# A change to a kernel

A Trainium2 kernel in raw Bass. Each change is traced through the code before it is run; then its result is given, and at the end why.

## The inputs

From the reference program:

~~~python
D_MODEL = 1024
BATCH = 1
SEQ = 2048
DEPTH = 2
CHUNK = 64
D_MIX = D_MODEL
HEAD_DIM = 64
ATT_WIDTH = D_MIX // 2
ATT_HEADS = ATT_WIDTH // HEAD_DIM
ATT_KV_HEADS = ATT_HEADS // 4
ATT_GROUP = ATT_HEADS // ATT_KV_HEADS
KV_WIDTH = ATT_KV_HEADS * HEAD_DIM
WINDOW = 128
WINDOW_CHUNKS = WINDOW // CHUNK
POOL_WIDTH = D_MIX // 4
POOL_WINDOWS = (2, 4, 8, 16)
POOL_GROUPS = len(POOL_WINDOWS)
POOL_GROUP_DIM = POOL_WIDTH // POOL_GROUPS
RET_WIDTH = D_MIX // 4
RET_HEADS = RET_WIDTH // HEAD_DIM
ROPE_BASE = 10000.0
IN_SIZES = (ATT_WIDTH, KV_WIDTH, KV_WIDTH, POOL_WIDTH, RET_WIDTH, RET_WIDTH, RET_WIDTH, RET_WIDTH)
D_IN = sum(IN_SIZES)
IN_SPLITS = [int(s) for s in np.cumsum(IN_SIZES)[:-1]]
N_EXPERTS = 32
N_EXPERT_GROUPS = 8
EXPERTS_PER_GROUP = N_EXPERTS // N_EXPERT_GROUPS
TOP_K = 2
D_EXPERT = D_MODEL // 2
EPS = 1e-6
kernel_name = "hybrid_swa_pool_retention_grouped_moe"
_drawn_inputs = setup_inputs
def setup_inputs(seed: int = 0) -> dict:
    key = jax.random.key(seed)
    ks = jax.random.split(key, 16)
    f32 = jnp.float32
    n = lambda k, shape, sc: jax.random.normal(k, shape, f32) * sc
    return {
        "x": n(ks[0], (BATCH, SEQ, D_MODEL), 1.0),
        "norm_mix": 1.0 + n(ks[1], (DEPTH, D_MODEL), 0.1),
        "w_in": n(ks[2], (DEPTH, D_MODEL, D_IN), D_MODEL ** -0.5),
        "q_norm": 1.0 + n(ks[3], (DEPTH, HEAD_DIM), 0.1),
        "k_norm": 1.0 + n(ks[4], (DEPTH, HEAD_DIM), 0.1),
        "sinks": n(ks[5], (DEPTH, ATT_HEADS), 0.5),
        "pool_w": n(ks[6], (DEPTH, POOL_GROUPS, POOL_GROUP_DIM, POOL_GROUP_DIM), POOL_GROUP_DIM ** -0.5),
        "pool_scale": 1.0 + n(ks[7], (DEPTH, POOL_WIDTH), 0.1),
        "w_out": n(ks[8], (DEPTH, D_MIX, D_MODEL), 0.5 * D_MIX ** -0.5),
        "norm_ffn": 1.0 + n(ks[9], (DEPTH, D_MODEL), 0.1),
        "router_w": n(ks[10], (D_MODEL, N_EXPERTS), D_MODEL ** -0.5),
        "router_b": n(ks[11], (N_EXPERTS,), 0.01),
        "w_gate": n(ks[12], (DEPTH, N_EXPERTS, D_MODEL, D_EXPERT), D_MODEL ** -0.5),
        "w_up": n(ks[13], (DEPTH, N_EXPERTS, D_MODEL, D_EXPERT), D_MODEL ** -0.5),
        "w_down": n(ks[14], (DEPTH, N_EXPERTS, D_EXPERT, D_MODEL), 0.5 * D_EXPERT ** -0.5),
    }
def setup_inputs(seed=0):
    import zlib
    import numpy as np
    out = dict(_drawn_inputs(seed))
    spreads = {}
    factors = {'sinks': 6.636}
    for name, (base, spread) in spreads.items():
        noise = np.random.default_rng([zlib.crc32(name.encode()), seed]).standard_normal(out[name].shape)
        drawn = base * np.exp(spread * noise) if base else spread * noise
        out[name] = __import__('jax').numpy.asarray(drawn.astype(out[name].dtype))
    for name, factor in factors.items():
        out[name] = (out[name] * factor).astype(out[name].dtype)
    return out
~~~

## The kernel

This version passes the check below. Parts that the changes do not touch are left out, as marked.

~~~python
from contextlib import ExitStack
import numpy as np
import concourse.bass as bass
from concourse import mybir
P = 128
SEQ, D, DEPTH = 2048, 1024, 2
TILES = SEQ // P
DC = D // P
DIN = 2048
HD = 64
QW, KVW, UW, RW = 512, 128, 256, 256
Q0, K0, V0 = 0, QW, QW + KVW
# ... lines 13 to 15 left out
NE, DE = 32, 512
FC = DE // P
NT = 168
WIDTHS = (NT,) * 6 + (160,) * 2 + (155,) * 2 + (150,) * 3 + (140,) * 3 + (135,) * 8 + (P,) * 8
# ... lines 20 to 25 left out
PIECE = D // 4
# ... lines 27 to 94 left out
def small_parameters(norm_mix, norm_ffn, q_norm, k_norm, sinks, pool_w, pool_scale, router_w, router_b):
    both = lambda a: np.concatenate([a, a], 1)[:, :, None]
# ... lines 97 to 103 left out
    router = np.broadcast_to(by_quarters(router_w, 0).reshape(1, P, DC * NE), (DEPTH, P, DC * NE))
# ... lines 105 to 108 left out
def program(nc, x, small, w_in, w_out, w_gate, w_up, w_down, consts_d, rot_d, pads_d, out):
# ... lines 110 to 112 left out
    with ExitStack() as ctx:
        def sb(name, cols, dt=F32):
# ... lines 115 to 117 left out
        bank = [ctx.enter_context(nc.psum_tensor(f"bank{i}", [P, 512], F32)) for i in range(8)]
        bA, bB, bC, bD, bE, bF, bIP0, bIP1 = bank
        bIP = [bIP0, bIP1]
        cst = sb("cst", NCONST)
        def const(name, p0=0, p1=P):
            at, n = CONSTS[name]
            return cst[p0:p1, at:at + n]
        ident, before, ones, causal = (const(n) for n in ("ident", "before", "ones", "causal"))
        wts = sb("wts", 24576)
        win = wts[:, 0:16384].rearrange("p (n d c) -> p n d c", n=4, d=DC)
        wout = wts[:, 16384:24576].rearrange("p (d c) -> p d c", d=DC)
# ... lines 129 to 134 left out
        rw = par[:, 284:540].rearrange("p (d e) -> p d e", d=DC)
# ... lines 136 to 145 left out
        stat = sb("stat", 64)
# ... lines 147 to 157 left out
        xr = [part("mix", D) for _ in range(2)]
        hq, hT = part("mix", D), part("mix", D).rearrange("p (d n) -> p d n", d=DC)
        proj = [part("mix", DIN) for _ in range(2)]
        h2n, h2T = part("mix", D), part("mix", D).rearrange("p (d n) -> p d n", d=DC)
# ... lines 162 to 173 left out
        dT = [part("mix", 256).rearrange("p (j n) -> p j n", j=2) for _ in range(2)]
# ... lines 175 to 177 left out
        logits4 = part("mix", P)
# ... lines 179 to 182 left out
        squares = part("mix", 512).bitcast(mybir.dt.bfloat16)
        eg, sg = part("mix", 256), part("mix", 256)
        mixT = part("mix", D).rearrange("p (d n) -> p d n", d=DC)
# ... lines 186 to 198 left out
        par_full, wout_full = sem("par_full"), sem("wout_full")
        win_scaled = sem("win_scaled")
        win_full = [sem(f"win_full{n}") for n in range(4)]
        xr_full, rt_full = ([sem(f"{n}_full{b}") for b in range(2)] for n in ("xr", "rt"))
        xf_full, xq_full = sem("xf_full"), sem("xq_full")
        x_stored, h_stored, table_clear = sem("x_stored"), sem("h_stored"), sem("table_clear")
# ... lines 205 to 210 left out
        sumsq_f, rf_ready, hT_ready = sem("sumsq_f"), sem("rf_ready"), sem("hT_ready")
        proj_psum, proj_ready = sem("proj_psum"), sem("proj_ready")
# ... lines 213 to 215 left out
        inner_ready, pe_h2T, h2T_ready, pe_router = sem("inner_ready"), sem("pe_h2T"), sem("h2T_ready"), sem("pe_router")
# ... lines 217 to 219 left out
        pe_rfb, rfb_ready, pool_ready = sem("pe_rfb"), sem("rfb_ready"), sem("pool_ready")
        pe_ycT, ycT_ready, pe_pv, attn_ready = sem("pe_ycT"), sem("ycT_ready"), sem("pe_pv"), sem("attn_ready")
        vw_ready = sem("vw_ready")
        pe_oproj, x_new = sem("pe_oproj"), sem("x_new")
        hq_full, pe_parts, h2T_half, r2_ready, sumsq_2, h2n_ready = sem("hq_full"), sem("pe_parts"), sem("h2T_half"), sem("r2_ready"), sem("sumsq_2"), sem("h2n_ready")
        parts_read, exp_router, picks_ready, pe_rank = sem("parts_read"), sem("exp_router"), sem("picks_ready"), sem("pe_rank")
        rank_read = sem("rank_read")
# ... lines 227 to 255 left out
        def wait_alone(e, s, value):
            e.wait_ge(s, value)
            e.sem_inc(passed, 1)
# ... lines 259 to 261 left out
        def has_next(s):
            return not isinstance(s, int) or s < TILES - 1
# ... lines 264 to 266 left out
        def half_count(l, s, b):
            if isinstance(s, int):
                return l * (TILES // 2 * 16) + (s // 2 + 1) * 16
            return l * (TILES // 2 * 16) + s * 8 + (16 if b == 0 else 8)
# ... lines 271 to 273 left out
        def rows(t):
            return bass.ds(t * P, P)
        @block.sync
        def _(e):
# ... lines 278 to 280 left out
            with e.Fori(0, DEPTH) as l:
                h0 = e.snap(halves)
                def load_x(dst, full, t):
                    with e.If(l == 0):
                        e.dma_start(dst, x[rows(t), :]).then_inc(full, 16)
                    with e.Else():
                        e.dma_start(dst, out[rows(t), :]).then_inc(full, 16)
                def load_par():
                    e.dma_start(par[:, :], small[bass.ds(l, 1)].rearrange("o p n -> p (o n)")).then_inc(par_full, 16)
                def load_pieces(t):
                    with e.If(l == 0):
                        for a in range(4):
                            e.dma_start(xq[32 * a:32 * a + 32, :].rearrange("p (g c) -> p g c", g=4),
                                        x[rows(t), PIECE * a:PIECE * a + PIECE].rearrange("(g s) c -> s g c", g=4)).then_inc(xq_full, 16)
                    with e.Else():
                        for a in range(4):
                            e.dma_start(xq[32 * a:32 * a + 32, :].rearrange("p (g c) -> p g c", g=4),
                                        out[rows(t), PIECE * a:PIECE * a + PIECE].rearrange("(g s) c -> s g c", g=4)).then_inc(xq_full, 16)
# ... lines 299 to 312 left out
                def rest():
                    e.dma_start(win[:, 3], w_in[bass.ds(l, 1), :, 1536:2048].rearrange(
                        "o (p d) c -> p (o d) c", p=P)).then_inc(win_full[3], 16)
                    e.dma_start(wout[:, :, :], w_out[bass.ds(l, 1)].rearrange(
                        "o (d p) c -> p (o d) c", p=P)).then_inc(wout_full, 16)
                    with e.If(l == 0):
                        wait_alone(e, x_adds, 1)
                        for k in range(PADS // P):
                            e.dma_start(hrows[SEQ + k * P:SEQ + (k + 1) * P, :], h2n).then_inc(pad_rows, 16)
# ... lines 322 to 335 stand in the diff
                        e.dma_start(rt[b].rearrange("p n h d -> p (n h d)"), rot_d[rows(s), :]).then_inc(rt_full[b], 16)
                        if has_next(s):
                            wait_alone(e, sumsq_f, t0 + 1)
                            load_x(xf, xf_full, s + 1)
                            wait_alone(e, hT_ready, t0 + 1)
                            load_pieces(s + 1)
                        if tail:
                            wait_alone(e, x_stored, (t0 - 1) * 16)
# ... lines 344 to 358 stand in the diff
                            src = w[bass.ds(l, 1), bass.ds(i, 1), :, :].rearrange("o u (p d) f -> p (o u d) f", d=DC)
                            e.dma_start(wexp[:, b, g, k * 2048:(k + 1) * 2048].rearrange("p (d f) -> p d f", d=4),
                                        src[:, 4 * g:4 * g + 4, :]).then_inc(w_full[g][b], 16)
                    if n is not None:
                        wait_alone(e, down_done, n + 1)
                    for k in range(2):
                        src = w_down[bass.ds(l, 1), bass.ds(i, 1), k * 256:(k + 1) * 256, :]
                        e.dma_start(wexp[:, b, 2, k * 2048:(k + 1) * 2048].rearrange("p (f c) -> p f c", f=2),
                                    src.rearrange("o u (f p) c -> p (o u f) c", p=P)).then_inc(w_full[2][b], 16)
# ... lines 368 to 376 left out
                wait_alone(e, slots_written, (l + 1) * TILES * 32)
# ... lines 378 to 403 left out
            e.wait_ge(x_stored, DEPTH * TILES * 16)
            e.wait_ge(h_stored, DEPTH * TILES * 16)
# ... lines 406 to 408 left out
        def _(e):
# ... lines 410 to 425 left out
            with e.Fori(0, DEPTH) as l:
                def step(s, b, front, back, tail):
# ... lines 428 to 434 left out
                    if front:
                        wait_alone(e, proj_ready, t0 * 4 + 3)
                        wait_alone(e, rt_full[b], half_count(l, s, b))
# ... lines 438 to 480 left out
                        e.tensor_tensor(dT[b], dT[b], uT[:, :, 16:], ALU.subtract).then_inc(pool_ready, 1)
# ... lines 482 to 494 left out
                wait_alone(e, h_stored, (l + 1) * TILES * 16)
                wait_alone(e, x_stored, (l + 1) * TILES * 16)
                e.wait_ge(pad_rows, PADS // P * 32)
                with e.Fori(0, R):
# ... lines 499 to 510 left out
                    def gather(i, b, w):
# ... lines 512 to 514 left out
                        wait_alone(e, tab_full[i % 4], (turn * tables_to(NE - 4 + i % 4) + tables_to(i)) * 64)
# ... lines 516 to 521 left out
                    def add(i, b, w):
# ... lines 523 to 525 left out
                        for g in range(GROUPS[i]):
                            wait_alone(e, y_scaled, turn * TURN_GROUPS + groups_to(i) + g + 1)
                            e.indirect_dma_start(opieces, bass.IndirectOffsetOnAxis(
                                ap=piece[:, i, g:g + 1].bitcast(U32), axis=0), ysb[b][:, g * PIECE:(g + 1) * PIECE], None,
                                compute_op=ALU.add).then_inc(added, 16)
# ... lines 531 to 542 left out
        def _(e):
# ... lines 544 to 548 left out
            with e.Fori(0, DEPTH) as l:
                e.wait_ge(par_full, (l + 1) * 16)
                def sumsq_front(s, b):
                    e.wait_ge(xf_full, (l * TILES + s + 1) * 16)
                    a(squares, xf, ACT.Square, accum_out=stat[:, 0:1]).then_inc(sumsq_f, 1)
# ... lines 554 to 570 left out
                def step(s, b, front, back, tail):
                    t0 = l * TILES + s
                    o = 1 - b
                    if back:
# ... lines 575 to 580 left out
                        e.wait_ge(proj_ready, t0 * 4)
                        a(eg, proj[o][:, RG0:RG0 + RW], ACT.Exp, scale=-1.0).then_inc(exp_gate, 1)
                    if front:
# ... lines 584 to 587 left out
                        e.wait_ge(proj_psum, t0 * 4 + 1)
                        a(proj[b][:, 0:512], bIP0[:, :], ACT.Copy, scale=rf[b]).then_inc(proj_ready, 1)
                        if isinstance(s, int) and s == 1:
                            folded(0)
                    if back:
# ... lines 593 to 598 left out
                        a(stat[:, 40:48], stat[:, 32:40], ACT.Exp).then_inc(exp_done, 1)
                    if front:
                        e.wait_ge(proj_psum, t0 * 4 + 2)
                        if not isinstance(s, int) or s > 0:
                            e.wait_ge(pool_ready, t0)
                        a(raw_uT.rearrange("p j n -> p (j n)"), bIP1[:, 256:512], ACT.Copy)
# ... lines 605 to 624 stand in the diff
                        e.wait_ge(pe_rfb, t0 + 1)
                        a(rfb, bA[:, 384:512], ACT.Copy).then_inc(rfb_ready, 1)
                        e.wait_ge(proj_psum, t0 * 4 + 3)
                        a(proj[b][:, 1024:1536], bIP0[:, :], ACT.Copy, scale=rf[b]).then_inc(proj_ready, 1)
                    if back:
                        e.wait_ge(pe_pT, t0)
                        for k in range(2):
                            a(prT[:, k].rearrange("p g n -> p (g n)"), (bC, bD)[k][:, :], ACT.Copy)
                        e.drain().then_inc(pT_ready, 1)
                    if front:
                        e.wait_ge(proj_psum, t0 * 4 + 4)
                        a(proj[b][:, 1536:2048], bIP1[:, :], ACT.Copy, scale=rf[b]).then_inc(proj_ready, 1)
# ... lines 637 to 644 stand in the diff
                    h = e.snap(halves)
                    turn = e.snap(turns)
                    w0 = WIDTHS[0]
# ... lines 648 to 651 left out
                    def y_scale(i, b):
# ... lines 653 to 655 left out
                        for g in range(GROUPS[i]):
                            y = ysb[b][:, g * PIECE:(g + 1) * PIECE]
                            a(y, y, ACT.Copy, scale=tab[:, i, g, 1:2].bitcast(F32)).then_inc(y_scaled, 1)
# ... lines 659 to 673 left out
        def _(e):
            v = nc.vector
            e.nop().then_inc(rank_read, 1)
# ... lines 677 to 702 left out
            def norm_front(l, s, b):
                e.wait_ge(sumsq_f, l * TILES + s + 1)
# ... lines 705 to 707 left out
            with e.Fori(0, DEPTH) as l:
# ... lines 709 to 715 left out
                def hT_of(s):
                    e.wait_ge(xq_full, (l * TILES + s + 1) * 64)
                    v.transpose(hT.rearrange("p d (g n) -> p g d n", g=4), xq)
                    e.drain().then_inc(hT_ready, 1)
# ... lines 720 to 722 left out
                def norm_2(s, o):
                    t0 = l * TILES + s
                    e.wait_ge(sumsq_2, t0)
                    rstd(stat[:, 5:6], stat[:, 4:5], D)
                    v.tensor_scalar(stat[:, 1:2], stat[:, 5:6], -1.0, None, ALU.mult).then_inc(r2_ready, 1)
                    if isinstance(s, int) and s == 1:
                        e.wait_ge(pad_rows, PADS // P * 32)
# ... lines 730 to 741 stand in the diff
                            v.tensor_tensor(iT.rearrange("p (j a) n -> p a j n", a=2)[:, k],
                                            (bE, bF)[k][:, 0:256].rearrange("p (j n) -> p j n", j=2),
# ... lines 744 to 753 left out
                        v.tensor_tensor(stat[:, 8:16], stat[:, 8:16], sink, ALU.max)
                        e.drain()
# ... lines 756 to 770 stand in the diff
                        v.tensor_scalar(eg, eg, 1.0, None, ALU.add)
                        e.drain()
# ... lines 773 to 778 left out
                        v.reciprocal(stat[:, 24:32], stat[:, 24:32])
                        e.drain()
                        v.tensor_tensor(pr.rearrange("p a g n -> p (a g) n"), pr.rearrange("p a g n -> p (a g) n"),
# ... lines 782 to 787 stand in the diff
                        e.drain().then_inc(kvd_read, 1)
                        v.tensor_tensor(state[b], kv, bc(const("gamma").unsqueeze(2), [P, 2, HD]), ALU.mult)
                        e.wait_ge(ysq_ready, t0)
                        v.tensor_reduce(stat[:, 48:52], ysq.rearrange("p a j e -> p (a j) e"), X, ALU.add)
                        e.drain()
                        rstd(stat[:, 48:52], stat[:, 48:52], HD)
                        for k in range(2):
# ... lines 795 to 805 stand in the diff
                        e.drain()
                        v.tensor_reduce(stat[:, 52:62], sq.rearrange("p (h d) -> p h d", h=10), X, ALU.add)
                        e.drain()
                        rstd(stat[:, 52:62], stat[:, 52:62], HD)
                        v.tensor_tensor(qn.rearrange("p (h d) -> p h d", h=8), proj[b][:, 0:512].rearrange("p (h d) -> p h d", h=8),
                                        bc(stat[:, 52:60].unsqueeze(2), [P, 8, HD]), ALU.mult)
                        for k in range(2):
                            v.tensor_tensor(kn.rearrange("p (g k d) -> p g k d", g=2, k=2)[:, :, k],
                                            proj[b][:, 512:640].rearrange("p (h d) -> p h d", h=2),
                                            bc(stat[:, 60:62].unsqueeze(2), [P, 2, HD]), ALU.mult)
                        e.drain().then_inc(qk_ready, 1)
# ... lines 817 to 835 stand in the diff
                    v.tensor_reduce(top, vals, X, ALU.max)
                    e.drain()
# ... lines 838 to 843 left out
                def route(l, s, b):
                    e.wait_ge(exp_router, l * TILES + s - 1)
                    v.tensor_scalar(es, es, 1.0, None, ALU.add)
                    e.drain()
                    v.reciprocal(sc, es)
                    e.drain()
                    v.tensor_tensor(bi, sc, rb, ALU.add)
                    e.drain()
                    of4 = bi.rearrange("p (g k) -> p g k", g=8)
                    other, own = bc(of4.unsqueeze(2), [P, 8, 4, 4]), bc(of4.unsqueeze(3), [P, 8, 4, 4])
                    b4 = bi.rearrange("p (g k j) -> p g k j", g=8, k=2)
                    v.tensor_tensor(g2, b4[:, :, :, 0], b4[:, :, :, 1], ALU.max)
                    v.tensor_tensor(g2n, b4[:, :, :, 0], b4[:, :, :, 1], ALU.min)
                    v.tensor_tensor(rivals[:, :, :, 4:8], other, own, ALU.is_equal)
                    e.drain()
                    v.tensor_tensor(g8[0], g2[:, :, 0], g2[:, :, 1], ALU.max)
                    v.tensor_tensor(g8[1], g2[:, :, 0], g2[:, :, 1], ALU.min)
                    v.tensor_tensor(g8[2], g2n[:, :, 0], g2n[:, :, 1], ALU.max)
                    v.tensor_tensor(rivals[:, :, :, 0:4], other, own, ALU.is_gt)
                    e.drain()
                    v.tensor_tensor(g8[1], g8[1], g8[2], ALU.max)
                    v.tensor_tensor(rivals[:, :, :, 4:8], rivals[:, :, :, 4:8],
                                    bc(const("ahead").rearrange("p (j k) -> p j k", j=4).unsqueeze(1), [P, 8, 4, 4]), ALU.mult)
                    e.drain()
                    v.tensor_tensor(g8[0], g8[0], g8[1], ALU.add)
                    v.tensor_reduce(losses, rivals.rearrange("p g j k -> p (g j) k"), X, ALU.add)
                    e.drain()
                    first_of(g8[0], 8, stat[:, 2:3], g8[3], const("rev8"))
                    hot = bc(g8[3].unsqueeze(2), [P, 8, 4])
                    by_group = lambda t: t.rearrange("p (g k) -> p g k", g=8)
                    v.scalar_tensor_tensor(out=by_group(pick), in0=by_group(losses), scalar=2.0, in1=hot,
                                           op0=ALU.is_lt, op1=ALU.mult).then_inc(picks_ready, 1)
                    for k, oh in enumerate((oh1, oh2)):
                        v.scalar_tensor_tensor(out=by_group(oh), in0=by_group(losses), scalar=float(k), in1=hot,
                                               op0=ALU.is_equal, op1=ALU.mult)
                    e.drain()
                    v.tensor_tensor_reduce(junk, oh1, sc, 1.0, 0.0, ALU.mult, ALU.add, stat[:, 6:7])
                    e.drain()
                    v.tensor_tensor_reduce(junk, oh2, sc, 1.0, 0.0, ALU.mult, ALU.add, stat[:, 7:8])
                    e.drain()
                    v.tensor_tensor(stat[:, 3:4], stat[:, 6:7], stat[:, 7:8], ALU.add)
                    e.drain()
                    v.reciprocal(stat[:, 3:4], stat[:, 3:4])
                    e.drain()
                def place(l, s, b):
                    t0 = l * TILES + s
                    e.wait_ge(slots_free, t0 - 1)
                    v.tensor_scalar(pay[b][:, :].bitcast(F32).rearrange("p (k c) -> p k c", k=2)[:, :, 1], stat[:, 6:8],
                                    stat[:, 3:4], None, ALU.mult)
                    v.tensor_copy(pay[b][:, :].rearrange("p (k c) -> p k c", k=2)[:, :, 0], tok[:, :])
                    e.drain()
                    e.wait_ge(pe_rank, t0 - 1)
                    v.tensor_tensor(slots, bE[:, 384:416], base[:, :], ALU.add)
                    e.drain()
                    v.tensor_tensor(base[:, :], bE[:, 416:448], base[:, :], ALU.add)
                    v.tensor_tensor_reduce(junk, oh1, slots, 1.0, 0.0, ALU.mult, ALU.add, slotf[:, 0:1])
                    e.drain()
                    v.tensor_tensor_reduce(junk, oh2, slots, 1.0, 0.0, ALU.mult, ALU.add, slotf[:, 1:2])
                    e.drain().then_inc(rank_read, 1)
                    v.tensor_copy(sloti[b][:, :], slotf).then_inc(slots_ready, 1)
                    v.tensor_scalar(tok[:, :], tok[:, :], float(4 * P), None, ALU.add)
# ... lines 905 to 937 left out
                with e.Fori(0, R):
                    h = e.snap(halves)
                    turn = e.snap(turns)
                    def x_in(i, n, b, w):
                        xT = xT_at(b, w)
                        e.wait_ge(gathered[b], (turn * LANE_GATHERS[b] + lane_gathers_to(i)) * 16)
                        if i >= 2:
                            e.wait_ge(gu_done, n * 2 + 2)
                        step = w // GROUPS[i]
                        for g in range(GROUPS[i]):
                            x_piece = xg[b][:, g * PIECE:(g + 1) * PIECE]
                            v.transpose(windows(xT_all[b], g * step, DC, 32 * GMAX, 32), x_piece)
                            e.drain()
                        e.nop().then_inc(x_turned, 1)
                        v.tensor_tensor(xT, xT, bc(gffn8.unsqueeze(2), [P, DC, w]), ALU.mult).then_inc(xT_ready, 1)
# ... lines 953 to 969 left out
                    def expert(i, half, b, w):
                        n = h * 2 + i
# ... lines 972 to 977 stand in the diff
                        v.tensor_tensor(hTm[:, 1:3], sgm[:, 1:3], bD[:, 0:3 * w].rearrange("p (k n) -> p k n", n=w)[:, 0::2],
# ... lines 979 to 986 stand in the diff
                    e.reg_add(turns, turns, 1)
        @block.tensor
        def _(e):
# ... lines 990 to 993 left out
            mm = nc.tensor.matmul
# ... lines 995 to 997 left out
            with e.Fori(0, DEPTH) as l:
                e.wait_ge(y_turned, e.snap(halves) * 2 + 1)
                e.wait_ge(par_full, (l + 1) * 16)
                def step(s, b, front, back, tail):
# ... lines 1002 to 1004 left out
                    def chunk(n, part=(0, DC)):
                        if not front:
                            return
                        if part[0] == 0:
                            if n == 0:
                                e.wait_ge(hT_ready, t0 + 1)
                            if n > 0:
                                e.wait_ge(win_scaled, l * (DC + 3) + DC + n)
                            if n < 2 and tail:
                                e.wait_ge(x_new, (t0 - 2) * 2 + n + 1)
                            if n >= 2 or first:
                                e.wait_ge(proj_ready, t0 * 4 + n - 1)
# ... lines 1017 to 1028 left out
                        if part[1] == DC:
                            i.then_inc(proj_psum, 1)
                    def y_at(a, j):
                        return (bE, bF)[a][:, 256 + 64 * j:320 + 64 * j]
                    def rank(t0):
# ... lines 1034 to 1040 stand in the diff
                        if not first:
                            e.wait_ge(pT_ready, t0 - 1)
                            e.wait_ge(ycT_ready, t0 - 1)
                        if tail:
                            e.wait_ge(rank_read, t0 - 1)
# ... lines 1046 to 1054 left out
                    def fold(j):
                        e.wait_ge(wout_full, (l + 1) * 16)
# ... lines 1057 to 1059 left out
                        for k in range(2):
                            i = mm((bA, bB)[k][:, :], pw[:, j], wout[:, 4 + j, 512 * k:512 * k + 512], start=True, stop=True)
                        i.then_inc(pe_fold, 1)
# ... lines 1063 to 1068 stand in the diff
                            for c in range(2):
                                for a in range(2):
                                    ph = slice(64 * a, 64 * a + 64)
# ... lines 1072 to 1080 left out
                        if not first:
                            e.wait_ge(attn_ready, t0 - 1)
                            e.wait_ge(z_ready, t0 - 1)
                        e.wait_ge(rT_ready, t0)
                        for j in range(2):
                            for a in range(2):
                                ph = slice(64 * a, 64 * a + 64)
                                mm((bE, bF)[a][:, j * P:(j + 1) * P], rT[ph, 2 + j], rT[ph, j], start=True, stop=True)
                        for j in range(2):
                            for a in range(2):
# ... lines 1091 to 1096 stand in the diff
                            dst = (bA, bB)[d // 4][:, (d % 4) * P:(d % 4) * P + P]
                            for a in range(4):
                                at = a * PIECE + d * 32
                                i = mm(dst[32 * a:32 * a + 32], xr[b][:, at:at + 32], ident, start=True, stop=True)
                        i.then_inc(pe_h2T, 1)
# ... lines 1102 to 1124 stand in the diff
                            ph = slice(64 * (h % 2), 64 * (h % 2) + 64)
                            mm(bB[ph, 64 * (h // 2):64 * (h // 2) + 64], rk[:, 256 + 64 * h:320 + 64 * h],
                               rv[:, 64 * h:64 * h + 64], start=True, stop=True)
# ... lines 1128 to 1134 left out
                    if back:
                        e.wait_ge(probs_ready, t0)
                        for a in range(2):
                            for g in range(4):
# ... lines 1139 to 1144 stand in the diff
                        e.wait_ge(z_ready, t0)
                        for g in range(2):
                            for c in range(2):
                                for a in range(2):
# ... lines 1149 to 1151 left out
                                    i = mm(dst, val, prT[:, a, 2 * g + c], start=True, stop=True)
                        i.then_inc(pe_pv, 1)
                        e.wait_ge(yc_ready, t0)
                        for j in range(2):
# ... lines 1156 to 1180 stand in the diff
                R = read_rounds(e, l)
                e.wait_ge(x_new, (l + 1) * TILES * 2)
                wait_alone(e, rank_read, (l + 1) * TILES + 1)
# ... lines 1184 to 1239 left out
    arrays.update((name, by_quarters(inputs[name], 2)) for name in ("w_gate", "w_up"))
# ... lines 1241 to 1249 left out
~~~

## The check

Each version is built for the chip and then run in the instruction-level simulator with its race detector on. The run must end, and the outputs must be finite and agree with the reference within bounds. A version can fail by a data race, a semaphore race, a deadlock, NaN or inf, wrong values, a read of memory that it has not written, or a refusal by the build. The simulator fills memory that was never written with NaN and refuses most reads of bytes that still belong to an earlier tile.

## Change 1, to the kernel above

~~~diff
--- before.py
+++ after.py
@@ -322,14 +322,25 @@
                             e.dma_start(out[SEQ + k * P:SEQ + (k + 1) * P, :], h2n).then_inc(pad_rows, 16)
                     e.dma_start(table.rearrange("(p n) k -> p (n k)", p=P),
                                 pads_d.rearrange("(p n) k -> p (n k)", p=P)).then_inc(table_clear, 16)
+                def store_x(s, b):
+                    t0 = l * TILES + s
+                    wait_alone(e, x_new, t0 * 2)
+                    e.dma_start(out[rows(s - 1), :], xr[1 - b]).then_inc(x_stored, 16)
+                    if s < TILES:
+                        wait_alone(e, h2T_ready if s > 1 else hT_ready, t0 - 1 if s > 1 else t0 + 1)
+                        wait_alone(e, x_stored, t0 * 16)
+                        for a in range(4):
+                            e.dma_start(hq[32 * a:32 * a + 32, :].rearrange("p (g c) -> p g c", g=4),
+                                        out[rows(s - 1), PIECE * a:PIECE * a + PIECE].rearrange("(g s) c -> s g c", g=4)).then_inc(hq_full, 16)
                 def step(s, b, front, back, tail):
                     t0 = l * TILES + s
+                    if s == TILES:
+                        wait_alone(e, proj_psum, (l + 1) * TILES * 4)
+                        load_weights(0, 0)
+                        store_x(TILES - 1, 1 - b)
                     if tail:
                         wait_alone(e, h2n_ready, t0 - 1)
                         e.dma_start(hrows[rows(s - 2), :], h2n).then_inc(h_stored, 16)
-                    if isinstance(s, int) and s == TILES:
-                        wait_alone(e, proj_psum, (l + 1) * TILES * 4)
-                        load_weights(0, 0)
                     if front:
                         if tail:
                             wait_alone(e, rope_ready, t0 - 1)
@@ -344,15 +355,8 @@
                         load_x(xr[b], xr_full[b], s)
                     if front and not back:
                         rest()
-                    if back:
-                        wait_alone(e, x_new, t0 * 2)
-                        e.dma_start(out[rows(s - 1), :], xr[1 - b]).then_inc(x_stored, 16)
-                        if front:
-                            wait_alone(e, h2T_ready if tail else hT_ready, t0 - 1 if tail else t0 + 1)
-                            wait_alone(e, x_stored, t0 * 16)
-                            for a in range(4):
-                                e.dma_start(hq[32 * a:32 * a + 32, :].rearrange("p (g c) -> p g c", g=4),
-                                            out[rows(s - 1), PIECE * a:PIECE * a + PIECE].rearrange("(g s) c -> s g c", g=4)).then_inc(hq_full, 16)
+                    if back and s != TILES - 1:
+                        store_x(s, b)
                 def load_weights(i, b, n=None):
                     for g in range(2):
                         for k, w in enumerate((w_gate, w_up)):
@@ -605,20 +609,27 @@
                         a(proj[b][:, 512:768], bIP1[:, 0:256], ACT.Copy, scale=rf[b]).then_inc(proj_ready, 1)
                         if isinstance(s, int) and s == 1:
                             folded(1)
-                    if tail:
-                        if not (front or back):
-                            e.wait_ge(pe_h2T, l + 1)
-                            a(h2T[:, 4:8], bB[:, :].rearrange("p (d n) -> p d n", d=4), ACT.Copy).then_inc(h2T_half, 1)
+                    def router():
                         e.wait_ge(pe_parts, t0 - 1)
                         a(logits4, bA[:, 0:P], ACT.Copy).then_inc(parts_read, 1)
                         e.wait_ge(r2_ready, t0 - 1)
                         e.wait_ge(pe_router, t0 - 1)
                         a(es, bA[:, 256:288], ACT.Exp, scale=stat[:, 1:2]).then_inc(exp_router, 1)
+                    def sumsq_new(s, o):
+                        e.wait_ge(x_new, (l * TILES + s) * 2)
+                        a(squares, xr[o], ACT.Square, accum_out=stat[:, 4:5]).then_inc(sumsq_2, 1)
+                    if tail and not back:
+                        e.wait_ge(pe_h2T, l + 1)
+                        a(h2T[:, 4:8], bB[:, :].rearrange("p (d n) -> p d n", d=4), ACT.Copy).then_inc(h2T_half, 1)
+                    if tail and s != TILES:
+                        router()
                     if back:
                         e.wait_ge(pe_ykv, t0)
                         for k in range(2):
                             a(ysq[:, k], (bE, bF)[k][:, 256:384].rearrange("p (h e) -> p h e", h=2), ACT.Square)
                         e.drain().then_inc(ysq_ready, 1)
+                    if s == TILES:
+                        sumsq_new(TILES - 1, b)
                     if front:
                         if isinstance(s, int) and s == 0:
                             scale_win(3)
@@ -637,8 +648,10 @@
                     if back:
                         e.wait_ge(pe_pv, t0)
                         a(mixT[:, 0:4].rearrange("p j n -> p (j n)"), bF[:, :], ACT.Copy).then_inc(attn_ready, 1)
-                        e.wait_ge(x_new, t0 * 2)
-                        a(squares, xr[o], ACT.Square, accum_out=stat[:, 4:5]).then_inc(sumsq_2, 1)
+                        if s == TILES:
+                            router()
+                        if s != TILES - 1:
+                            sumsq_new(s, o)
                 steps(e, step)
                 R = read_rounds(e, l)
                 with e.Fori(0, R):
@@ -730,12 +743,28 @@
                     else:
                         e.wait_ge(h_stored, (t0 - 1) * 16)
                     v.tensor_scalar(h2n, xr[o], stat[:, 5:6], None, ALU.mult).then_inc(h2n_ready, 1)
+                def add_x(s, o, k):
+                    e.wait_ge(pe_oproj, (l * TILES + s - 1) * 2 + k + 1)
+                    if k == 0:
+                        e.wait_ge(xr_full[o], half_count(l, s - 1, o))
+                    cols = slice(512 * k, 512 * k + 512)
+                    v.tensor_tensor(xr[o][:, cols], xr[o][:, cols], bIP[k][:, :], ALU.add).then_inc(x_new, 1)
                 def step(s, b, front, back, tail):
                     t0 = l * TILES + s
                     o = 1 - b
+                    def h2T_in():
+                        if back:
+                            e.wait_ge(hq_full, (l * (TILES - 1) + s - 1) * 64)
+                            v.transpose(h2T.rearrange("p d (g n) -> p g d n", g=4), hq)
+                        else:
+                            e.wait_ge(pe_h2T, l + 1)
+                            v.tensor_copy(h2T[:, 0:4], bA[:, :].rearrange("p (d n) -> p d n", d=4))
+                        e.drain().then_inc(h2T_ready, 1)
                     if back:
                         e.wait_ge(pe_qkrT, t0)
                         v.tensor_copy(rT.rearrange("p j n -> p (j n)"), bE[:, :]).then_inc(rT_ready, 1)
+                    if s == TILES:
+                        add_x(TILES - 1, b, 0)
                     if back:
                         e.wait_ge(pe_scores, t0)
                         for k in range(2):
@@ -756,15 +785,9 @@
                         v.tensor_scalar(stat[:, 16:24], stat[:, 8:16], -1.0, None, ALU.mult)
                         v.tensor_tensor(stat[:, 32:40], sink, stat[:, 8:16], ALU.subtract)
                         e.drain().then_inc(neg_max, 1)
-                    if tail:
-                        if front or back:
-                            e.wait_ge(hq_full, (l * (TILES - 1) + s - 1) * 64)
-                            v.transpose(h2T.rearrange("p d (g n) -> p g d n", g=4), hq)
-                        else:
-                            e.wait_ge(pe_h2T, l + 1)
-                            v.tensor_copy(h2T[:, 0:4], bA[:, :].rearrange("p (d n) -> p d n", d=4))
-                        e.drain().then_inc(h2T_ready, 1)
-                        if not (front or back):
+                    if tail and s != TILES:
+                        h2T_in()
+                        if not back:
                             norm_2(TILES, 1 - TILES % 2)
                     if back:
                         e.wait_ge(exp_gate, t0)
@@ -782,6 +805,8 @@
                                         bc(stat[:, 24:32].unsqueeze(2), [P, 8, P]), ALU.mult).then_inc(probs_ready, 1)
                     if front and has_next(s):
                         norm_front(l, s + 1, o)
+                    if s == TILES:
+                        add_x(TILES - 1, b, 1)
                     if back:
                         e.wait_ge(pe_ykv, t0)
                         v.tensor_tensor(kv, bB[:, 0:128].rearrange("p (j e) -> p j e", j=2), state[o], ALU.add)
@@ -795,11 +820,16 @@
                             v.tensor_tensor(z[:, k], (bE, bF)[k][:, 256:384].rearrange("p (h e) -> p h e", h=2),
                                             bc(stat[:, 48 + 2 * k:50 + 2 * k].unsqueeze(2), [P, 2, HD]), ALU.mult)
                         e.drain().then_inc(z_ready, 1)
-                    if tail:
+                    if s == TILES:
+                        norm_2(TILES - 1, b)
+                    if tail and s != TILES:
                         route(l, s, b)
                     if back:
                         e.wait_ge(pe_ycT, t0)
                         v.tensor_copy(mixT[:, 6:8].rearrange("p j n -> p (j n)"), bE[:, 0:256]).then_inc(ycT_ready, 1)
+                    if s == TILES:
+                        h2T_in()
+                        route(l, s, b)
                     if front:
                         e.wait_ge(proj_ready, t0 * 4 + 2)
                         v.tensor_tensor(sq, proj[b][:, 0:640], proj[b][:, 0:640], ALU.mult)
@@ -817,19 +847,17 @@
                     if front and has_next(s) and not back:
                         e.wait_ge(proj_psum, t0 * 4 + 4)
                         hT_of(s + 1)
-                    if back:
-                        for k in range(2):
-                            e.wait_ge(pe_oproj, (t0 - 1) * 2 + k + 1)
-                            if k == 0:
-                                e.wait_ge(xr_full[o], half_count(l, s - 1, o))
-                            cols = slice(512 * k, 512 * k + 512)
-                            v.tensor_tensor(xr[o][:, cols], xr[o][:, cols], bIP[k][:, :], ALU.add).then_inc(x_new, 1)
-                            if k == 0 and front and has_next(s):
-                                hT_of(s + 1)
-                            if k == 0 and tail:
-                                place(l, s, b)
-                        if front:
-                            norm_2(s, o)
+                    if back and s < TILES - 1:
+                        add_x(s, o, 0)
+                        hT_of(s + 1)
+                        if tail:
+                            place(l, s, b)
+                        add_x(s, o, 1)
+                        norm_2(s, o)
+                    elif s == TILES:
+                        add_x(s, o, 0)
+                        add_x(s, o, 1)
+                        place(l, s, b)
                     elif tail:
                         place(l, s, b)
                 def first_of(vals, width, top, hot, rev):
@@ -972,6 +1000,8 @@
                         sgm, hTm = at_width(sgm_all, w), at_width(hTm_all, w)
                         if i >= 1:
                             y_turn(i - 1, n - 1, 1 - b, WIDTHS[i - 1])
+                        if i < NE - 1:
+                            x_in(i + 1, n + 1, 1 - b, WIDTHS[i + 1])
                         e.wait_ge(silu_done, n * 3 + 1)
                         v.tensor_tensor(hTm[:, 0], sgm[:, 0], gu_at(0, 1, w), ALU.mult).then_inc(hid_ready, 1)
                         e.wait_ge(silu_done, n * 3 + 2)
@@ -979,8 +1009,6 @@
                                         ALU.mult).then_inc(hid_ready, 1)
                         e.wait_ge(silu_done, n * 3 + 3)
                         v.tensor_tensor(hTm[:, 3], sgm[:, 3], gu_at(3, 1, w), ALU.mult).then_inc(hid_ready, 1)
-                        if i < NE - 1:
-                            x_in(i + 1, n + 1, 1 - b, WIDTHS[i + 1])
                     experts(expert)
                     y_turn(NE - 1, h * 2 + NE - 1, 1, WIDTHS[-1])
                     e.reg_add(halves, halves, NE // 2)
@@ -1034,7 +1062,33 @@
                         e.wait_ge(picks_ready, t0 - 1)
                         mm(bE[:, 384:416], before, pick, start=True, stop=True)
                         mm(bE[:, 416:448], ones, pick, start=True, stop=True).then_inc(pe_rank, 1)
-                    if not front:
+                    def project(t1, o, k, part):
+                        for n in range(*part):
+                            d = (4, 5, 0, 1, 2, 3, 6, 7)[n]
+                            if n == 0:
+                                e.wait_ge(wout_full, (l + 1) * 16)
+                                wait_alone(e, pool_ready, t1)
+                            if n == 2:
+                                e.wait_ge(attn_ready, t1)
+                            if n == 6:
+                                e.wait_ge(ycT_ready, t1)
+                            i = mm(bIP[k][:, :], dT[o][:, d - 4] if d in (4, 5) else mixT[:, d],
+                                   wout[:, d, 512 * k:512 * k + 512], start=(n == 0), stop=(n == DC - 1))
+                        if part[1] == DC:
+                            i.then_inc(pe_oproj, 1)
+                    def router_parts():
+                        e.wait_ge(h2T_ready, t0 - 1)
+                        if not back:
+                            e.wait_ge(h2T_half, l + 1)
+                        for d in range(DC):
+                            i = mm(bA[32 * (d % 4):32 * (d % 4) + 32, 0:P], rw[:, d], h2T[:, d], start=(d < 4), stop=(d >= 4))
+                        i.then_inc(pe_parts, 1)
+                    def router_fold():
+                        e.wait_ge(parts_read, t0 - 1)
+                        mm(bA[:, 256:288], logits4, const("fold"), start=True, stop=True).then_inc(pe_router, 1)
+                    if s == TILES:
+                        e.wait_ge(proj_ready, (t0 - 1) * 4 + 3)
+                        project(t0 - 1, b, 0, (0, 4))
                         e.wait_ge(rank_read, t0 - 1)
                         e.wait_ge(kvd_read, t0 - 1)
                     if back:
@@ -1063,6 +1117,8 @@
                     chunk(0)
                     if first:
                         fold(0)
+                    if s == TILES:
+                        project(t0 - 1, b, 0, (4, DC))
                     if back:
                         e.wait_ge(qkT_ready, t0)
                         for g in range(2):
@@ -1091,6 +1147,9 @@
                                 ph = slice(64 * a, 64 * a + 64)
                                 i = mm(y_at(a, j), rT[ph, j], state[o][ph, j], start=False, stop=False, skip_group_check=True)
                         i.then_inc(pe_scores, 1)
+                    if s == TILES:
+                        e.wait_ge(proj_ready, (t0 - 1) * 4 + 4)
+                        project(t0 - 1, b, 1, (0, DC))
                     if tail and not (front or back):
                         e.wait_ge(x_new, (t0 - 1) * 2)
                         for d in range(DC):
@@ -1102,23 +1161,18 @@
                     chunk(1)
                     if first:
                         fold(1)
-                    if tail:
-                        e.wait_ge(h2T_ready, t0 - 1)
-                        if not (front or back):
-                            e.wait_ge(h2T_half, l + 1)
-                        for d in range(DC):
-                            i = mm(bA[32 * (d % 4):32 * (d % 4) + 32, 0:P], rw[:, d], h2T[:, d], start=(d < 4), stop=(d >= 4))
-                        i.then_inc(pe_parts, 1)
+                    if tail and s != TILES:
+                        router_parts()
                     chunk(2, (0, 4))
-                    if tail:
+                    if tail and front:
                         e.wait_ge(parts_read, t0 - 1)
                     if front:
                         if first:
                             e.wait_ge(fold_ready, l * 2 + 2)
                         e.wait_ge(rf_ready, t0 + 1)
                         mm(bA[:, 384:512], ones, diag[b], start=True, stop=True).then_inc(pe_rfb, 1)
-                    if tail:
-                        mm(bA[:, 256:288], logits4, const("fold"), start=True, stop=True).then_inc(pe_router, 1)
+                    if tail and s != TILES:
+                        router_fold()
                     if back:
                         rv = proj[o][:, RV0:RV0 + RW]
                         for h in range(4):
@@ -1139,6 +1193,9 @@
                                 i = tr((bC, bD)[a][:, g * P:(g + 1) * P], pr[:, a, g])
                         i.then_inc(pe_pT, 1)
                     chunk(3, (0, 4))
+                    if s == TILES:
+                        e.wait_ge(x_new, (t0 - 2) * 2 + 1)
+                        project(t0, o, 0, (0, 2))
                     if back:
                         e.wait_ge(pT_ready, t0)
                         e.wait_ge(vw_ready, t0)
@@ -1156,25 +1213,26 @@
                             i = tr(bE[:, j * P:(j + 1) * P], yc[:, j * P:(j + 1) * P])
                         i.then_inc(pe_ycT, 1)
                     chunk(3, (4, DC))
-                    if tail and not back:
-                        rank(t0)
-                    if back:
-                        e.wait_ge(wout_full, (l + 1) * 16)
-                        wait_alone(e, pool_ready, t0)
+                    if back and s < TILES - 1:
                         for k in range(2):
-                            if front:
-                                e.wait_ge(proj_ready, t0 * 4 + 3 + k)
-                            elif k == 0:
-                                e.wait_ge(x_new, (t0 - 2) * 2 + 2)
-                            for n, d in enumerate((4, 5, 0, 1, 2, 3, 6, 7)):
-                                if n == 2 and k == 0:
-                                    e.wait_ge(attn_ready, t0)
-                                if n == 6 and k == 0:
-                                    e.wait_ge(ycT_ready, t0)
-                                i = mm(bIP[k][:, :], dT[o][:, d - 4] if d in (4, 5) else mixT[:, d], wout[:, d, 512 * k:512 * k + 512], start=(n == 0), stop=(n == DC - 1))
-                            i.then_inc(pe_oproj, 1)
+                            e.wait_ge(proj_ready, t0 * 4 + 3 + k)
+                            project(t0, o, k, (0, DC))
                             if k == 0 and tail:
                                 rank(t0)
+                    elif s == TILES:
+                        project(t0, o, 0, (2, 6))
+                        router_parts()
+                        project(t0, o, 0, (6, DC))
+                        router_fold()
+                        e.wait_ge(x_new, (t0 - 2) * 2 + 2)
+                        project(t0, o, 1, (0, DC))
+                        rank(t0)
+                    elif tail:
+                        if back:
+                            e.wait_ge(ycT_ready, t0)
+                        else:
+                            e.wait_ge(rank_read, t0 - 1)
+                        rank(t0)
                 steps(e, step)
                 e.wait_ge(keys_ready, l + 1)
                 mm(bB[:, 0:64], ones, hot_keys[:, :], start=True, stop=True).then_inc(pe_order, 1)
~~~

### Trace

1. Hunks in diff order.
- Sync: `store_x(s, b)` gathers the `x_new` wait, the `out` store and the `hq` reload. At s=16, `load_weights(0, 0)` and `store_x(15, 1)` come first; step 15 stores nothing to `out`.
- Scalar: `router()` and `sumsq_new()` become functions. At s=16, `sumsq_new(15, b)` follows `ysq`, and `router()` follows `attn_ready`.
- Vector: `add_x` and `h2T_in` become functions. At s=16, tile 14's adds, `norm_2(15, b)`, `h2T_in` and `route` move. Step 15's closing block keeps only `place`.
- Vector experts: `x_in(i + 1, ...)` moves above the `silu_done` waits.
- Tensor: `project`, `router_parts` and `router_fold` become functions. Tile 14 is projected inside step 16 (bIP0, bIP1). Tile 15's bank-0 group is split (0,2), (2,6), (6,8). `rank` is re-placed.

2. Which steps are special? `has_next` (`not isinstance(s, int) or s < TILES - 1`) allows for a middle loop with symbolic s. The driver `steps` is left out. Steps 16 (back, tail) and 17 (tail) are integers by their use. The new tests `s == TILES`, `s != TILES - 1` and `s < TILES - 1` have no `isinstance` guard. With a loop value, `s == TILES` has to be decided false while the program is built. `e.If(l == 0)` shows that a comparison on a loop value can be an object. Whether Python's truth test folds it from the range is not printed. This stays a risk and not a finding.

3. Tile 14's projection, l=0, s=16, t0=16, b=0. The start waits `proj_ready` for 15*4+3=63, so the scalar engine has read chunk 2 out of bIP0. Step 15's `chunk(0)` had waited `x_new` 13*2+1=27, so tile 13's add has left that bank. `project(15, 0, 0, (0, 4))` reads `dT[0]` after `pool_ready` 15 and `mixT[:, 0:2]` after `attn_ready` 15; in the later `project(15, 0, 0, (4, DC))`, n=6 waits `ycT_ready` 15. `project(15, 0, 1, ...)` waits `proj_ready` 64, which frees bIP1. `pe_oproj` reaches 29, then 30. Both banks close.

4. Can `mixT` be overwritten under tile 14's reads? The scalar engine rewrites `mixT[:, 0:4]` after `pe_pv` 16, and the vector engine rewrites `mixT[:, 6:8]` after `pe_ycT` 16. Both increments follow tile 14's two projections on PE. The Trainium skill page on TensorE says matmuls start and complete in program order, so the reads are over. `dT[0]` would next belong to tile 16, absent from this layer.

5. Tile 15's projection. `e.wait_ge(x_new, (t0 - 2) * 2 + 1)` is 29: the vector engine has read bIP0. The second bank waits 30. The split group stays in bIP0, with `start` only at n=0 and `stop` at n=7. Intervening matmuls go to other banks: pv, bE transposes, `router_parts` in bA. No other `start` clears bIP0's bits. Tile 15 reads `dT[1]` and waits `pool_ready` 16.

6. Vector order against PE at s=16. Vector copies `rT`, then waits `pe_oproj` 29. PE needs only pT_ready 15, ycT_ready 15, rank_read 15, attention and pool results of step 15, plus its own transposes. `add_x(15, 0, 0)` waits `xr_full[0]` at `half_count(0, 14, 0)`=128, tile 14's load. After `probs_ready`, vector waits `pe_oproj` 30. PE issues that projection directly after `pe_scores`, without waiting for `probs_ready`. No cycle there.

7. Does the early norm deadlock? Scalar does `ysq`, then `sumsq_new(15, 0)` waits `x_new` 30. Vector has added both halves before it waits `ysq_ready` 16. `norm_2(15, 0)` then waits `sumsq_2` 15, and `h_stored` for 14 stores, finished from sync's step 15. It writes `stat[:, 1:2]`; the previous reader is the step-15 `es` exponential, and step 15's `route` waited `exp_router` 14. Closed.

8. Sync at s=16. `proj_psum` 64 is met by PE's step 15; the expert-0 load overlays `win`, whose last reads those are. `store_x(15, 1)` waits `x_new` 15*2=30 and stores rows(14) from `xr[0]`. It then waits `h2T_ready` 14 (hq consumed) and `x_stored` 240, and reloads `hq`. `h2T_in` waits 15*64=960 on `hq_full`: tiles 0 to 14. Every participating DMA completes its 16 before that total. Next, `h2n_ready` 15 comes from `norm_2(15, 0)`. Finally `store_x(16, 0)` waits 32 and stores rows(15) from `xr[1]`. Rows and buffers agree.

9. Router at s=16. PE `router_parts` waits `h2T_ready` 15. Vector gives it after the `ycT` copy, before `route`. Scalar reaches `router()` after `attn_ready` 16, which `project(16, 1, 0, (2, 6))` also needs; both precede the router. `router_fold` waits `parts_read` 15, so the PE write to bA never meets the scalar read. Scalar then waits `r2_ready` 15 and `pe_router` 15; both come. `route` waits `exp_router` 15. The scalar read of bA at step 15 is ordered by `proj_ready` 64.

10. Last PSUM hand-overs. Step 17's transposes into bA and bB wait `x_new` 32. Vector's `add_x(16, 1, 1)` follows `route`, which followed `exp_router` 15, so the scalar read of bA[:, 256:288] is finished. `sumsq_new(16, 1)` waits `x_new` 32, later than `norm_2(15)`'s read of `stat[:, 4:5]`.

11. `rank`. At s=15 it waits `ycT_ready` 15, so vector has left bE[:, 0:256]; scalar's `ysq` read is covered by PE's `z_ready`. At s=16 `project` waits `ycT_ready` 16 at n=6. `picks_ready` 15 comes from `route`, before vector waits `pe_oproj` 31. At s=17 the wait is `rank_read` 16, given by step 16's `place`, starting from the initial `nop` increment. `place` at s=15 falls to `elif tail`. The final 17 is reached.

12. Ordinary step 3 and step 1. `back and s < TILES - 1` runs `add_x` 0, `hT_of`, `place` when tail, `add_x` 1, `norm_2`: the old order. At s=1 `store_x` picks `hT_ready` 2, as before. `project` repeats `wait_alone(e, pool_ready, t1)` for k=1; the threshold is already met, so only `passed` grows.

13. Experts. `x_in(i + 1, n + 1, 1 - b)` now precedes hidden products. It needs `gathered[1 - b]` and `gu_done`. The `gu_done` increments are left out, so whether expert i's own gate/up matmuls enter that threshold cannot be counted. The moved call still follows `y_turn(i - 1)`, which feeds `y_scaled` and `add(i - 1)`. It writes only `xT` of the other lane. Its old position also preceded `y_turn(i)`, so a gather that depended on that would have hung already. A hold-up would need PE to free a gate/up bank inside one expert; no printed line shows this.

14. Weighing. No printed access loses its order. The riskiest new access is tile 15's partial group in bIP0 while tile 14's sum may still be read; `e.wait_ge(x_new, (t0 - 2) * 2 + 1)` closes it. Two risks rest on lines left out: the truth of `s == TILES` on a loop value (refusal or deadlock if it does not fold) and the `gu_done` threshold. The forecast is a pass.

Verdict before the run: it passes the check (chance of passing: 73 in 100).

### Result

The version passed the check. It also gave the right result on a Trainium2 chip.

## Why change 1 passed

A near version failed with a data race:

~~~text
PsumBankConflict: PSUM bank conflict (core 0): DVE READ(bank4) and the earlier PE WRITE(bank4) both use PSUM bank 4, partitions 0-31, and nothing orders them: the earlier instruction is PE instruction #1946 and engine DVE is only synchronized with PE instructions through #1940.
Prior Instruction I-16020 :  PE Matmult out=[dt.float32@bank4_set+416:[[512, 128], [1, 32]]] in=[dt.float32@arena_set+26176:[[26440, 128], [1, 32]], dt.float32@cst_set+256:[[790, 128], [1, 128]]] start_tensor_calc=True stop_tensor_calc=True tile_size=(128, 128) tile_position=(0, 0)  update:S[pe_rank]++1
[cut]
~~~

From that version to this one:

~~~diff
--- before.py
+++ after.py
@@ -1229,5 +1229,7 @@
                         rank(t0)
                     elif tail:
-                        if not back:
+                        if back:
+                            e.wait_ge(ycT_ready, t0)
+                        else:
                             e.wait_ge(rank_read, t0 - 1)
                         rank(t0)
~~~

The easiest place to break is `rank(t0)` at s=15. Earlier steps project the tile first, and that projection's `e.wait_ge(ycT_ready, t0)` at n == 6 stood before `rank(t0)`. This change moves tile 14's projection into step 16, so that protection leaves step 15. The branch `elif tail: if back: e.wait_ge(ycT_ready, t0)` restores it: PE writes bE[:, 384:448] only after vector has copied `bE[:, 0:256]` into `mixT[:, 6:8]`.

Without that wait the near version failed on bank 4, which is bE. Offset 416 and `S[pe_rank]++1` identify the write as `mm(bE[:, 416:448], ones, pick, ...)`. The message does not name the DVE instruction. It is likely the ycT copy: DVE is synchronized through #1940, likely the last transpose, which raises `pe_ycT`. Four `chunk(3, (4, DC))` matmuls, if one per d, and the two rank matmuls then reach #1946.

The deciding rule is the Trainium skill's PSUM page: two engines may not use one bank and quadrant at once, even at disjoint columns. The message applies it. This version passed the check and gave the right result on a chip.

The trace in hindsight. Step 11 decided it: at s=15 `rank` "waits `ycT_ready` 15, so vector has left bE[:, 0:256]". Step 14 instead called bIP0 the riskiest access.

Step 6 is false in "PE needs only pT_ready 15, ycT_ready 15, rank_read 15": PE also waits `proj_ready` 63 and `kvd_read` 15. Both come from step 15's work, so its no-cycle finding stands. The other recounted thresholds hold.

Steps 2 and 13 rested on left-out lines. The pass settles both for this check: `s == TILES` builds and behaves as required, and the moved `x_in` does not hang on `gu_done`.

To carry over. When work is moved out of a loop step, list the semaphore waits inside it and check whether a later matmul left in that step relied on one to keep another engine off its PSUM bank, disjoint columns included.
